# A change to a kernel

A Trainium2 kernel in raw Bass. Each change is traced through the code before it is run; then its result is given, and at the end why.

## The inputs

From the reference program:

~~~python
D_MODEL = 1024
BATCH = 1
SEQ = 256
DEPTH = 1
SC_WIDTH = D_MODEL
CONV_K = 3
GMLP_WIDTH = D_MODEL
GMLP_GROUPS = 8
GMLP_GROUP_DIM = GMLP_WIDTH // GMLP_GROUPS
CHUNK = 128
N_EXPERTS = 32
TOP_K = 4
D_FF = D_MODEL
SWIGLU_LIMIT = 7.0
SWIGLU_ALPHA = 1.702
MOE_BLOCK = 256
NORM_EPS = 1e-6
D_IN = 3 * SC_WIDTH + 2 * GMLP_WIDTH + 2 * D_MODEL
kernel_name = "hybrid_conv_gmlp_moe_adaln_trunk"
_drawn_inputs = setup_inputs
def setup_inputs(seed: int = 0) -> dict:
    key = jax.random.key(seed)
    ks = jax.random.split(key, 19)
    def nrm(k, shape, std):
        return jax.random.normal(k, shape, jnp.float32) * std
    return {
        "x": nrm(ks[0], (BATCH, SEQ, D_MODEL), 1.0),
        "c": nrm(ks[1], (BATCH, D_MODEL), 1.0),
        "w_ada": nrm(ks[2], (DEPTH, D_MODEL, 6 * D_MODEL), 0.5 * D_MODEL ** -0.5),
        "b_ada": nrm(ks[3], (DEPTH, 6 * D_MODEL), 0.1),
        "norm_mix_g": 1.0 + nrm(ks[4], (DEPTH, D_MODEL), 0.05),
        "w_in": nrm(ks[5], (DEPTH, D_MODEL, D_IN), D_MODEL ** -0.5),
        "conv_w": nrm(ks[6], (DEPTH, CONV_K, SC_WIDTH), CONV_K ** -0.5),
        "w_spatial": nrm(ks[7], (DEPTH, GMLP_GROUPS, CHUNK, CHUNK), CHUNK ** -0.5),
        "b_spatial": 1.0 + nrm(ks[8], (DEPTH, GMLP_GROUPS, CHUNK), 0.1),
        "ln_v_g": 1.0 + nrm(ks[9], (DEPTH, GMLP_WIDTH), 0.05),
        "w_out": nrm(ks[10], (DEPTH, D_MODEL, D_MODEL), D_MODEL ** -0.5),
        "norm_ffn_g": 1.0 + nrm(ks[11], (DEPTH, D_MODEL), 0.05),
        "router_w": nrm(ks[12], (DEPTH, D_MODEL, N_EXPERTS), D_MODEL ** -0.5),
        "router_b": nrm(ks[13], (DEPTH, N_EXPERTS), 0.01),
        "w_gate_up": nrm(ks[14], (DEPTH, N_EXPERTS, D_MODEL, 2 * D_FF), D_MODEL ** -0.5),
        "b_gate_up": nrm(ks[15], (DEPTH, N_EXPERTS, 2 * D_FF), 0.02),
        "w_down": nrm(ks[16], (DEPTH, N_EXPERTS, D_FF, D_MODEL), D_FF ** -0.5),
        "b_down": nrm(ks[17], (DEPTH, N_EXPERTS, D_MODEL), 0.02),
        "final_norm_g": 1.0 + nrm(ks[18], (D_MODEL,), 0.05),
    }
def setup_inputs(seed=0):
    import zlib
    import numpy as np
    out = dict(_drawn_inputs(seed))
    spreads = {}
    factors = {'b_spatial': 3.601, 'ln_v_g': 6.097, 'router_b': 11.754, 'b_gate_up': 8.0, 'b_down': 8.0}
    for name, (base, spread) in spreads.items():
        noise = np.random.default_rng([zlib.crc32(name.encode()), seed]).standard_normal(out[name].shape)
        drawn = base * np.exp(spread * noise) if base else spread * noise
        out[name] = __import__('jax').numpy.asarray(drawn.astype(out[name].dtype))
    for name, factor in factors.items():
        out[name] = (out[name] * factor).astype(out[name].dtype)
    return out
~~~

## The kernel

This version passes the check below. Parts that the changes do not touch are left out, as marked.

~~~python
import concourse.bass as bass
from concourse import mybir
from contextlib import ExitStack
def hybrid_trunk(nc, x_in, c_in, w_ada, b_ada, norm_mix_g, w_in, conv_w, w_spatial, b_spatial, ln_v_g,
                 w_out, norm_ffn_g, router_w, router_b, w_gate_up, b_gate_up, w_down, b_down,
                 final_norm_g, out):
    f32r = mybir.dt.float32r
    f32, i32, u32, bf16 = mybir.dt.float32, mybir.dt.int32, mybir.dt.uint32, mybir.dt.bfloat16
    ALU, ACT, AX = mybir.AluOpType, mybir.ActivationFunctionType, mybir.AxisListType
    ds = bass.ds
    P = 128
    DEPTH, D, D_IN = w_in.shape
    T = x_in.shape[1]
    E = router_w.shape[2]
    FF = w_down.shape[2]
    NG = w_spatial.shape[1]
    TOP_K = 4
    LIMIT, ALPHA, EPS = 7.0, 1.702, 1e-6
    TA = T // P
    KT = D // P
    HALF = 512
    NH = D // HALF
    CAP = 32
    MAXR = T // CAP
    NQ = P // CAP
    QC = D // NQ
# ... lines 27 to 29 left out
    QW = HALF // P
    assert DEPTH == 1 and T == 2 * P and D == 2 * HALF and FF == D and NG == KT and E == 32
    SC_X, SC_B, SC_C, U_, V_, GATE_A, GATE_B = range(7)
# ... lines 33 to 37 left out
    SPLITS = 2
# ... lines 39 to 45 left out
    split_units = [n for n, u in enumerate(units) if u[0] != "ada"]
# ... lines 47 to 50 left out
    with ctx:
        def sb(name, shape, dt=f32):
            return ctx.enter_context(nc.sbuf_tensor(name, shape, dt))
        def sem(name):
            return ctx.enter_context(nc.semaphore(name))
# ... lines 56 to 69 left out
        hT = sb("hT", [P, KT, T])
        mT = sb("mT", [P, KT, T])
        x_sb = sb("x_sb", [P, TA, D])
        HV = sb("HV", [P, TA, D])
        mod = sb("mod", [P, 3, HALF])
        EW = sb("EW", [P, 3 * HALF])
        b_gu = sb("b_gu", [P, HALF])
        ident = sb("ident", [P, P])
        iota = sb("iota", [P, CAP])
        pos = sb("pos", [P, TA, E])
        wts = sb("wts", [P, TA, E])
        cols = sb("cols", [P, 5 * KT])
        stat = sb("stat", [P, 64])
# ... lines 83 to 85 left out
        accA = tmp[:, 0:D].rearrange("p (t n) -> p t n", n=T)
        accB = tmp[:, D:2 * D].rearrange("p (t n) -> p t n", n=T)
        accC = tmp[:, 2 * D:3 * D].rearrange("p (t n) -> p t n", n=T)
        ws_nat = tmp[:, 0:D].rearrange("p (g s) -> p g s", g=NG)
        bs_all = tmp[:, 3 * D:4 * D].rearrange("p (g t) -> p g t", g=NG)
# ... lines 91 to 98 stand in the diff
        rb = late[:, 7 * P + E:7 * P + 2 * E]
        cT = late[:, 7 * P + 2 * E:7 * P + 2 * E + KT]
        shm = late[:, 7 * P + 2 * E + KT:7 * P + 2 * E + 2 * KT]
        scm = late[:, 7 * P + 2 * E + 2 * KT:7 * P + 2 * E + 3 * KT]
        sig = late[:, 8 * P:8 * P + HALF]
        stmp = late[:, 8 * P + HALF:8 * P + 2 * HALF]
        junk = [tmp[:, D:2 * D], tmp[:, 2 * D:3 * D]]
# ... lines 106 to 123 stand in the diff
            return slot(n, 2).rearrange("p (k n) -> p k n", k=KT)[:, rows_, :]
        PAIRS = SLOTS // 2
        GATE, UP, DOWN = range(3)
        TURN = PAIRS
# ... lines 128 to 134 left out
        S = work[:, 0:256].rearrange("p (a s) -> p a s", a=TA)
        Sw = work[:, 256:512].rearrange("p (a s) -> p a s", a=TA)
        SwT = work[:, 512:512 + T]
        hg = work[:, 768:768 + QC]
        hTg = work[:, 1024:1024 + QC].rearrange("p (q s) -> p q s", q=KQ)
        actT = work[:, 1280:1280 + QC].rearrange("p (q s) -> p q s", q=KQ)
        wts4 = work[:, 1280:1280 + TA * P].rearrange("p (a n) -> p a n", a=TA)
        sel = work[:, 1536:1536 + P].rearrange("p (j s) -> p j s", j=4)
        work2 = hT[:, :, :].rearrange("p k t -> p (k t)")
        yw = work2[:, 0:QC]
        yr = work2[:, QC:2 * QC]
        yp = work2[:, 2 * QC:2 * QC + PARTS * QC // 2].bitcast(bf16).rearrange("p (m n) -> p m n", m=PARTS)
        ST = work2[:, 4 * QC:4 * QC + T // 2].bitcast(bf16)
        gs, sg, ua = EW[:, 0:QC], EW[:, HALF:HALF + QC], EW[:, 2 * HALF:2 * HALF + QC]
        gfin = slot(block_slot(3 * (E - 2) + UP))[:, 0:D]
# ... lines 150 to 155 stand in the diff
        s_slot = [sem(f"s_slot{n}") for n in range(RING)]
        ada_used = sem("ada_used"); split_h = sem("split_h"); split_l = sem("split_l")
        c_ident = sem("c_ident"); c_iota = sem("c_iota"); c_late = sem("c_late"); pool_step = sem("pool_step")
        ws_masked = sem("ws_masked")
        dve_step = sem("dve_step")
        act_step = sem("act_step")
# ... lines 162 to 170 left out
        sec_act = sem("sec_act")
        sec_dve = sem("sec_dve")
        sp_done = sem("sp_done"); sp_used = sem("sp_used"); m_sum = sem("m_sum"); mh_ready = sem("mh_ready"); m_ready = sem("m_ready")
        hh_ready = sem("hh_ready"); hl_ready = sem("hl_ready")
# ... lines 175 to 181 stand in the diff
        wT_ready = sem("wT_ready"); table_ready = sem("table_ready"); y_zero = sem("y_zero"); pos_moved = sem("pos_moved"); over_ready = sem("over_ready")
        y_open = sem("y_open"); dn_zero = sem("dn_zero"); yw_ready = sem("yw_ready"); st_ready = sem("st_ready"); y_cut = sem("y_cut"); y_rest = sem("y_rest")
        s_block = [[sem(f"s_block{r}{q}") for q in range(4)] for r in range(PAIRS)]
        s_ready = sem("s_ready"); sw_ready = sem("sw_ready"); sel_ready = sem("sel_ready")
        gathered = sem("gathered"); hg_ready = sem("hg_ready"); hTg_done = sem("hTg_done")
# ... lines 187 to 196 left out
        out_v = w_out[0].rearrange("(k p) n -> p k n", p=P)
        gu_v = w_gate_up[0].rearrange("e (q k p) n -> e q p k n", k=2, p=P)
        dn_v = w_down[0].rearrange("e (q k p) n -> e q p k n", k=2, p=P)
        SS, VAR, STD, RST = 0, 4, 6, 8
# ... lines 201 to 206 stand in the diff
            return dve_order.index((h, s, b)) + 1
        act_order = [(h, s, b) for h in range(NH) for s in SECTIONS if s in (SC_C, GATE_A, U_, GATE_B) for b in range(2)]
        def act_bank(h, s, b):
            return act_order.index((h, s, b)) + 1
# ... lines 211 to 219 left out
        def part_of(t, c):
            k = KT // SPLITS
# ... lines 222 to 224 left out
        def _(sp):
            sp.dma_start(rows[4 * KT:5 * KT, :], c_in[0].rearrange("(k p) -> k p", p=P)).then_inc(s_rows, 16)
            sp.dma_start(rows[0:KT, :], norm_mix_g[0].rearrange("(k p) -> k p", p=P)).then_inc(s_rows, 16)
            sp.dma_start(rows[KT:4 * KT, :], conv_w[0].rearrange("j (k p) -> (j k) p", p=P)).then_inc(s_rows, 16)
            sp.dma_start(x_sb[:, :, :], x_in[0].rearrange("(a p) n -> p a n", p=P)).then_inc(s_x, 16)
            for n, (kind, s, h) in enumerate(units):
                if n >= RING:
                    m = n - RING
                    if m in ada_units:
                        sp.wait_ge(ada_used, ada_units.index(m) + 1)
                    else:
                        sp.wait_ge(split_l, SPLITS * (split_units.index(m) + 1))
# ... lines 237 to 243 left out
                if n == split_units[0]:
                    k = KT // SPLITS
                    sp.dma_start(dst[:, 0:k, :], src[:, 0:k, :]).then_inc(s_first, 16)
                    sp.dma_start(dst[:, k:KT, :], src[:, k:KT, :]).then_inc(s_slot[n % RING], 16)
                else:
                    sp.dma_start(dst, src).then_inc(s_slot[n % RING], 16)
                if n == split_units[1]:
                    sp.dma_start(ws_nat, w_spatial[0].rearrange("g t s -> t g s")).then_inc(s_ws, 16)
                    sp.dma_start(bs_all, b_spatial[0].partition_broadcast(P)).then_inc(s_bs, 16)
                    sp.dma_start(lng, ln_v_g[0].partition_broadcast(P)).then_inc(s_lng, 16)
                if n == split_units[3]:
                    for j in range(4):
                        sp.dma_start(mod[32 * j:32 * j + 32, 1:3, :], ba[j][1:3].partition_broadcast(32)).then_inc(s_bada_rest, 16)
                if n == split_units[5]:
                    gf = norm_ffn_g[0].rearrange("(j n) -> j n", j=NH)
                    for j in range(NH):
                        sp.dma_start(gffn[32 * j:32 * j + 32, :], gf[j].partition_broadcast(32)).then_inc(s_gffn, 16)
                    sp.dma_start(rw, router_w[0].rearrange("(k p) e -> p k e", p=P)).then_inc(s_rw, 16)
                    sp.dma_start(rb, router_b[0].partition_broadcast(P)).then_inc(s_rw, 16)
                    sp.dma_start(b_gu[:, :], b_gate_up[0].rearrange("e (j n) -> (e j) n", j=4)).then_inc(s_bgu, 16)
                    sp.wait_ge(cols_ready, 1)
                    sp.dma_start(b_dn[0:E, :], b_down[0]).then_inc(s_bdn, 16)
            def load(b, e, qs=range(4)):
                src = (gu_v[e, :, :, :, 0:FF], gu_v[e, :, :, :, FF:2 * FF], dn_v[e, :, :, :, :])[b % 3]
# ... lines 268 to 278 stand in the diff
            load(2, 0, (2, 3))
            load(3, 1, (0, 1))
            sp.wait_ge(mix_done, TA * NH)
            load(3, 1, (2, 3))
            load(4, 1)
            sp.wait_ge(table_ready, 1)
            load(1, 0, (3,))
            with sp.Fori(0, TURNS) as i:
                for b in range(PAIRS, PAIRS + 3 * TURN):
                    sp.wait_ge(released, 3 * TURN * i + b - PAIRS + 1)
                    load(b, TURN * i + b // 3)
            b = 3 * E - 1
            sp.wait_ge(released, b - PAIRS + 1)
            load(b, E - 1)
            sp.wait_ge(released, 3 * (E - 2) + UP + 1)
            sp.dma_start(gfin, final_norm_g[:].partition_broadcast(P)).then_inc(s_gfin, 16)
            for a in range(TA):
                sp.wait_ge(o_ready, NH * (a + 1))
                sp.dma_start(out[0, a * P:(a + 1) * P, :], x_sb[:, a, :]).then_inc(s_out, 16)
            sp.wait_ge(s_out, 16 * TA)
# ... lines 299 to 336 left out
        def _(act):
            A = nc.scalar.activation
            for j in range(4):
                act.dma_start(mod[32 * j:32 * j + 32, 0, :], ba[j][0].partition_broadcast(32)).then_inc(s_bada, 16)
            act.wait_ge(s_x, 16)
            for a in range(TA):
                A(junk[a], x_sb[:, a, :], ACT.Square, accum_out=stat[:, SS + a:SS + a + 1]).then_inc(x_sq, 1)
            act.wait_ge(x_var, 1)
            A(stat[:, STD:STD + TA], stat[:, VAR:VAR + TA], ACT.Sqrt).then_inc(x_std, 1)
            act.wait_ge(cols_ready, 1)
            A(cT, cols[:, 4 * KT:5 * KT], ACT.Silu).then_inc(silu_done, 1)
            def split_high(j, cs=range(SPLITS)):
                n = split_units[j]
                src = raw_slot(n).rearrange("p (k n) -> p k n", k=KT)
                for c in cs:
# ... lines 352 to 357 left out
                    A(part_of(wh[j % 2], c), part_of(src, c), ACT.Copy).then_inc(split_h, 1)
# ... lines 359 to 361 left out
            for k in range(KT // 2, KT):
                A(hf[:, k, :], B[k // 2][:, T * (k % 2):T * (k % 2) + T], ACT.Identity,
                  scale=scm[:, k:k + 1], bias=shm[:, k:k + 1]).then_inc(hT_act, 1)
            act.wait_ge(hT_dve, KT // 2)
            A(part_of(hh, 0), part_of(hf, 0), ACT.Copy).then_inc(hh_ready, 1)
            act.wait_ge(hT_act, KT // 2)
            A(part_of(hh, 1), part_of(hf, 1), ACT.Copy).then_inc(hh_ready, 1)
            split_high(0, (1,))
            split_high(1)
            for h in range(NH):
                split_high(2 + h)
                for a in range(TA):
                    act.wait_ge(v_done, NH * h + a + 1)
                    A(HV[:, a, h * HALF:(h + 1) * HALF], B[4 + 2 * h + a][:, :], ACT.Gelu,
                      accum_out=stat[:, VS + 2 * a + h:VS + 2 * a + h + 1]).then_inc(v_gelu, 1)
            act.wait_ge(v_mu, 1)
            for a in range(TA):
                A(junk[a], HV[:, a, :], ACT.Square, bias=stat[:, NMU + a:NMU + a + 1],
                  accum_out=stat[:, VSS + a:VSS + a + 1]).then_inc(v_sq, 1)
            act.wait_ge(v_var, 1)
            A(stat[:, VSTD:VSTD + TA], stat[:, VVAR:VVAR + TA], ACT.Sqrt).then_inc(v_std, 1)
            def m_high(h, b):
                act.wait_ge(m_sum, 2 * h + b + 1)
                A(mh[:, 4 * h + 2 * b:4 * h + 2 * b + 2, :], accB[:, 2 * b:2 * b + 2, :], ACT.Copy).then_inc(mh_ready, 1)
            for h in range(NH):
                for n, s in enumerate(SECTIONS):
                    for b in range(2):
# ... lines 389 to 397 left out
                        if s == SC_C:
# ... lines 399 to 402 left out
                            A(accA[:, 2 * b:2 * b + 2, :], bank.rearrange("p (t n) -> p t n", n=T), ACT.Copy).then_inc(sec_act, 1)
                        elif s == U_:
                            if h > 0:
                                act.wait_ge(m_sum, 2 * (h - 1) + b + 1)
                            A(accC[:, 2 * b:2 * b + 2, :], bank.rearrange("p (t n) -> p t n", n=T), ACT.Gelu).then_inc(sec_act, 1)
                        else:
# ... lines 409 to 413 left out
                                act.wait_ge(sec_dve, dve_bank(h, GATE_A, 1) if b == 0 else dve_bank(h, GATE_B, 0))
                            A(sig, bank, ACT.Sigmoid).then_inc(sec_act, 1)
                m_high(h, 1)
# ... lines 417 to 442 stand in the diff
                n = act.snap(rnd, min_val=0, max_val=ALL_ROUNDS)
                act.wait_ge(gmin_ready, n + 1)
                A(sg, gs, ACT.Sigmoid, scale=ALPHA).then_inc(sig_ready, 1)
                if not last:
                    act.wait_ge(gathered, n + 2)
                    A(hg, Db[:, 0:QC], ACT.Copy).then_inc(hg_ready, 1)
                act.wait_ge(actT_done, n + 1)
                A(actT, Xb[:, 0:QC].rearrange("p (q s) -> p q s", q=KQ), ACT.Copy).then_inc(actT_ready, 1)
                act.wait_ge(swT_done, n + 1)
                A(SwT, Ub[:, 0:T], ACT.Copy, accum_out=stat[:, WSL:WSL + 1]).then_inc(swT_ready, 1)
                act.wait_ge(down_done, n + 1)
                act.wait_ge(swT_ready, n + 2)
                A(yw, Db[:, 0:QC], ACT.Copy, scale=stat[:, WSL:WSL + 1]).then_inc(yw_ready, 1)
                act.reg_add(rnd, rnd, 1)
            def expert(e, last=False):
                more = act.value_load(rounds[0:1, ds(e, 1)], min_val=0, max_val=MAXR - 1)
# ... lines 459 to 462 left out
            act.wait_ge(table_ready, 1)
# ... lines 464 to 468 left out
            for h in range(NH):
                act.wait_ge(gf_done, h + 1)
                A(HV[:, 0, h * HALF:(h + 1) * HALF], B[4 + h][:, :], ACT.Copy).then_inc(gf_sb, 1)
            for n in range(TA * NH):
                act.wait_ge(x3_ready, n + 1)
                a, h = n // NH, n % NH
                A(EW[:, HALF * (n % 2):HALF * (n % 2) + HALF], x_sb[:, a, h * HALF:(h + 1) * HALF], ACT.Square,
                  accum_out=stat[:, SS3 + 2 * a + h:SS3 + 2 * a + h + 1]).then_inc(x3_sq, 1)
                act.wait_ge(x3_sq, n + 1)
                if n % NH == NH - 1:
                    act.wait_ge(x3_var, a + 1)
                    A(stat[:, STD3 + a:STD3 + a + 1], stat[:, VAR3 + a:VAR3 + a + 1], ACT.Sqrt).then_inc(x3_std, 1)
        @block.vector
        def _(dve):
            V = nc.vector
            steps = [0]
            def step(ins):
                steps[0] += 1
                ins.then_inc(dve_step, 1)
                dve.wait_ge(dve_step, steps[0])
            dve.wait_ge(x_sq, TA)
            V.tensor_scalar(stat[:, VAR:VAR + TA], stat[:, SS:SS + TA], 1.0 / D, EPS, ALU.mult, ALU.add).then_inc(x_var, 1)
            dve.wait_ge(x_std, 1)
            step(V.reciprocal(stat[:, RST:RST + TA], stat[:, STD:STD + TA]))
            for a in range(TA):
                V.tensor_scalar(HV[:, a, :], x_sb[:, a, :], stat[:, RST + a:RST + a + 1], None, ALU.mult).then_inc(xn_ready, 1)
# ... lines 495 to 497 left out
            V.tensor_copy(cond, cT.unsqueeze(2).broadcast_to([P, KT, 32])).then_inc(cond_ready, 1)
            def add_bias(i):
# ... lines 500 to 504 left out
                V.tensor_tensor(mod[:, i, :], B[7][:, :], mod[:, i, :], ALU.add).then_inc(mod_ready, 1)
# ... lines 506 to 510 left out
            V.scalar_tensor_tensor(scm.rearrange("p (j q) -> p j q", j=NH), mt[:, 2:4, :, 0], 1.0,
                                   cols[:, 0:KT].rearrange("p (j q) -> p j q", j=NH), ALU.add, ALU.mult).then_inc(scale_ready, 1)
# ... lines 513 to 534 left out
            V.tensor_scalar(stat[:, NMU:NMU + TA], stat[:, NMU:NMU + TA], -1.0 / D, None, ALU.mult).then_inc(v_mu, 1)
            dve.wait_ge(v_sq, TA)
            V.tensor_scalar(stat[:, VVAR:VVAR + TA], stat[:, VSS:VSS + TA], 1.0 / D, EPS, ALU.mult, ALU.add).then_inc(v_var, 1)
# ... lines 538 to 540 left out
            for a in range(TA):
                step(V.tensor_scalar(HV[:, a, :], HV[:, a, :], stat[:, NMU + a:NMU + a + 1],
                                     stat[:, VRST + a:VRST + a + 1], ALU.add, ALU.mult))
                V.tensor_tensor(HV[:, a, :], HV[:, a, :], lng, ALU.mult).then_inc(v_ready, 1)
# ... lines 545 to 551 left out
            for h in range(NH):
                for n, s in enumerate(SECTIONS):
                    for b in range(2):
# ... lines 555 to 561 left out
                        if s == SC_X:
# ... lines 563 to 566 left out
                            V.tensor_tensor(accA[:, two, :], accA[:, two, :], bank, ALU.mult).then_inc(sec_dve, 1)
# ... lines 568 to 574 left out
                        elif s == SC_B:
                            dve.wait_ge(sec_done, m + 1)
                            V.tensor_tensor(accB[:, two, :], accB[:, two, :], bank, ALU.mult).then_inc(sec_dve, 1)
                            dve.wait_ge(sec_dve, dve_bank(h, s, b))
                        elif s == GATE_A:
                            dve.wait_ge(sec_act, act_bank(h, s, b))
                            V.tensor_tensor(accB[:, two, :], accB[:, two, :], tiles(sig), ALU.mult).then_inc(sec_dve, 1)
                        elif s == U_:
                            c = 2 * h + b
                            dve.wait_ge(sp_done, c + 1)
                            bias = bs_all[:, 4 * h + 2 * b:4 * h + 2 * b + 2, :].unsqueeze(2).broadcast_to([P, 2, TA, P])
                            V.tensor_tensor(stmp.rearrange("p (t a n) -> p t a n", t=2, a=TA),
                                            B[6][:, :].rearrange("p (t a n) -> p t a n", t=2, a=TA), bias, ALU.add).then_inc(sp_used, 1)
                            dve.wait_ge(sp_used, c + 1)
                            dve.wait_ge(sec_act, act_bank(h, s, b))
                            step(V.tensor_tensor(accC[:, two, :], accC[:, two, :], tiles(stmp), ALU.mult))
                        elif s == GATE_B:
                            dve.wait_ge(sec_act, act_bank(h, s, b))
                            V.tensor_tensor(accC[:, two, :], accC[:, two, :], tiles(sig), ALU.mult).then_inc(sec_dve, 1)
                            dve.wait_ge(sec_dve, dve_bank(h, s, b))
                            V.tensor_tensor(accB[:, two, :], accB[:, two, :], accC[:, two, :], ALU.add).then_inc(m_sum, 1)
                    if s == U_:
# ... lines 597 to 637 stand in the diff
            for a in range(TA):
                step(V.max_index(topi[:, a, :], top[:, a, :], logits[:, a, :]))
            step(V.tensor_copy(topf, topi))
            oh = onehot.rearrange("p (a j) e -> p a j e", a=TA)
            for a in range(TA):
# ... lines 643 to 663 stand in the diff
                                    pos[:, a, ds(e, 1)], None, ALU.is_equal).then_inc(s_ready, 1)
            def select_weighted(e):
                for a in range(TA):
                    V.tensor_scalar(Sw[:, a, :].rearrange("p (g s) -> p g s", g=NQ), iota[:, :].unsqueeze(1).broadcast_to([P, NQ, CAP]),
                                    pos[:, a, ds(e, 1)], wts[:, a, ds(e, 1)], ALU.is_equal, ALU.mult).then_inc(sw_ready, 1)
            def select_bias(e):
                V.tensor_copy(sel, ident[:, ds(4 * e, 4)].unsqueeze(2).broadcast_to([P, 4, CAP])).then_inc(sel_ready, 1)
# ... lines 671 to 677 stand in the diff
            select_weighted(0)
            select_bias(0)
            dve.wait_ge(hTg_done, 1)
            V.tensor_copy(hTg, G[:, 0:QC].rearrange("p (q s) -> p q s", q=KQ)).then_inc(hTg_ready, 1)
            rnd = dve.alloc_register("dve_round")
            dve.reg_mov(rnd, 0)
            dve.wait_ge(table_ready, 1)
            def one_round(e, follower, last=False):
                n = dve.snap(rnd, min_val=0, max_val=ALL_ROUNDS)
                if not last:
                    dve.wait_ge(sw_ready, TA * n + TA)
                    V.tensor_scalar(pos[:, :, ds(e, 1)], pos[:, :, ds(e, 1)], -float(CAP), None, ALU.add).then_inc(pos_moved, 1)
                    dve.wait_ge(gathered, n + 1)
# ... lines 691 to 693 left out
                V.tensor_scalar(gs, G[:, 0:QC], LIMIT, None, ALU.min).then_inc(gmin_ready, 1)
                dve.wait_ge(sig_ready, n + 1)
                V.tensor_tensor(gs, gs, sg, ALU.mult).then_inc(gs_ready, 1)
                dve.wait_ge(up_done, n + 1)
                V.tensor_scalar(ua, Ub[:, 0:QC], LIMIT, -LIMIT, ALU.min, ALU.max).then_inc(clip_done, 1)
                dve.wait_ge(gs_ready, n + 1)
                dve.wait_ge(clip_done, n + 1)
                V.scalar_tensor_tensor(ua, ua, 1.0, gs, ALU.add, ALU.mult).then_inc(act_ready, 1)
                if not last:
                    dve.wait_ge(hTg_done, n + 2)
                    V.tensor_copy(hTg, G[:, 0:QC].rearrange("p (q s) -> p q s", q=KQ)).then_inc(hTg_ready, 1)
# ... lines 705 to 731 left out
            for a in range(TA):
                for g in range(NQ):
                    cs = slice(g * QC, (g + 1) * QC)
                    dve.wait_ge(gf_sb, NH if a else g * QC // HALF + 1)
                    step(V.tensor_tensor(HV[:, 1, cs], Yb[g][:, a * QC:(a + 1) * QC], HV[:, 0, cs], ALU.mult))
                    ins = V.tensor_tensor(x_sb[:, a, cs], x_sb[:, a, cs], HV[:, 1, cs], ALU.add)
# ... lines 738 to 742 left out
            for a in range(TA):
# ... lines 744 to 750 left out
                for h in range(NH):
                    cs = slice(h * HALF, (h + 1) * HALF)
# ... lines 753 to 755 left out
        def _(pe):
            M = nc.tensor.matmul
            TR = nc.tensor.transpose
            def arrived(n):
                pe.wait_ge(s_slot[n % RING], 16 * (n // RING + 1))
            def split_ready(j, k):
                if k % (KT // SPLITS) == 0:
                    pe.wait_ge(split_l, SPLITS * j + k // (KT // SPLITS) + 1)
# ... lines 764 to 769 left out
            TR(B[6][:, 0:5 * KT], rows, ident[0:5 * KT, 0:5 * KT]).then_inc(rowsT_done, 1)
# ... lines 771 to 797 left out
            for h in range(NH):
                if h == 0:
                    pe.wait_ge(scale_ready, 1)
                for c in range(SPLITS):
                    if h == 0:
                        pe.wait_ge(hl_ready, c + 1)
                    for a in range(TA):
# ... lines 805 to 808 left out
                        if c == SPLITS - 1:
                            t.then_inc(v_done, 1)
            pe.wait_ge(ws_masked, 1)
            for g in range(NG):
                t = TR(B[2 + g // 4][:, P * (g % 4):P * (g % 4) + P], ws_nat[:, g, :], ident[:, :])
            t.then_inc(wsT_done, 1)
            def spatial(c):
                if c == 0:
                    pe.wait_ge(v_ready, TA)
                    pe.wait_ge(v_gelu, TA * NH)
                else:
                    pe.wait_ge(sp_used, c)
                for g in (2 * c, 2 * c + 1):
                    for a in range(TA):
                        o = T * (g % 2) + P * a
                        t = M(B[6][:, o:o + P], HV[:, a, g * P:(g + 1) * P], wsT[:, g, :], start=True, stop=True)
                t.then_inc(sp_done, 1)
            for h in range(NH):
# ... lines 827 to 834 stand in the diff
                        if m >= 4 and m < 6:
                            pe.wait_ge(v_gelu, m - 3)
                        if m >= 6:
                            m0 = m - 6
# ... lines 839 to 843 left out
                        for tt in range(2):
                            for k in range(KT):
                                split_ready(j, k)
                                cs = slice(P * (2 * b + tt), P * (2 * b + tt) + P)
# ... lines 848 to 857 stand in the diff
            for h in range(NH):
                j = NH + NS * NH + h
                for ks in (range(0, KT - 2), range(KT - 2, KT)):
                    for a in range(TA):
                        for k in ks:
                            if h + a == 0 and k % 2 == 0:
                                pe.wait_ge(m_ready, k // 2 + 1)
                            split_ready(j, k)
                            ts = slice(a * P, (a + 1) * P)
                            t = product(B[TA * h + a][:, :], k, (mh[:, k, ts], ml[:, k, ts]), (wh[j % 2][:, k, :], wl[j % 2][:, k, :]))
                        if ks[-1] == KT - 1:
# ... lines 869 to 910 stand in the diff
                        t = M(Db[CAP * g:CAP * g + CAP, 0:QC], S[:, a, CAP * g:CAP * g + CAP], HV[:, a, g * QC:(g + 1) * QC],
                              start=(a == 0), stop=(a == TA - 1))
                t.then_inc(gathered, 1)
            def turn(dst, src, signal):
                for q in range(KQ):
                    t = TR(dst[:, P * q:P * q + P], src[:, P * q:P * q + P], ident[:, :])
                t.then_inc(signal, 1)
            def open_sum(g):
# ... lines 919 to 940 stand in the diff
            pe.reg_mov(rnd, 0)
            def stream(dst, src, b, uses, first):
                for k in range(KT):
                    if k % 2 == 0:
                        pe.wait_ge(s_block[b % PAIRS][k // 2], 16 * uses)
                    for g in range(NQ):
                        t = M(dst[CAP * g:CAP * g + CAP, 0:QC], src[:, k % KQ, CAP * (k // KQ):CAP * (k // KQ) + CAP],
                              w_half(block_slot(b), k)[:, g * QC:(g + 1) * QC], start=(first and k == 0), stop=(k == KT - 1))
                return t
            def bias(dst, j0):
                ts = [M(dst[CAP * g:CAP * g + CAP, 0:QC], sel[:, j0 + g // 2, :], b_gu[:, QC * (g % 2):QC * (g % 2) + QC],
                        start=True, stop=False) for g in range(NQ)]
                return ts[0]
            def scatter():
                for a in range(TA):
                    for m in range(PARTS):
                        for g in range(NQ):
                            rows_ = slice(CAP * g, CAP * g + CAP)
# ... lines 959 to 961 left out
            def one_round(e, b, turns, done, last=False):
# ... lines 963 to 967 left out
                stream(G, hTg, b + GATE, uses[GATE], False).then_inc(gate_done, 1)
# ... lines 969 to 973 left out
                if not last:
                    pe.wait_ge(yw_ready, n + 1)
                    pe.wait_ge(s_ready, TA * n + 2 * TA)
# ... lines 977 to 984 left out
                if not last:
                    pe.wait_ge(hg_ready, n + 2)
# ... lines 987 to 992 left out
                stream(Db, actT, b + DOWN, uses[DOWN], True).then_inc(down_done, 1)
# ... lines 994 to 1034 left out
~~~

## The check

Each version is built for the chip and then run in the instruction-level simulator with its race detector on. The run must end, and the outputs must be finite and agree with the reference within bounds. A version can fail by a data race, a semaphore race, a deadlock, NaN or inf, wrong values, a read of memory that it has not written, or a refusal by the build. The simulator fills memory that was never written with NaN and refuses most reads of bytes that still belong to an earlier tile.

## Change 1, to the kernel above

~~~diff
--- before.py
+++ after.py
@@ -91,8 +91,8 @@
         wsT = tmp[:, 4 * D:5 * D].rearrange("p (g t) -> p g t", g=NG)
         lng = tmp[:, 5 * D:6 * D]
         late = tmp[:, 6 * D:8 * D]
-        below = late[:, 0:P]
-        ones = late[:, P:2 * P]
+        below = late[:, 0:P // 2].bitcast(bf16)
+        ones = late[:, P:P + P // 2].bitcast(bf16)
         rw = late[:, 3 * P:3 * P + KT * E].rearrange("p (k e) -> p k e", k=KT)
         cond = late[:, 5 * P:5 * P + KT * 32].rearrange("p (k r) -> p k r", k=KT)
         stack = late[:, 7 * P:7 * P + E]
@@ -106,18 +106,21 @@
         hf = tmp[:, D:3 * D].rearrange("p (k t) -> p k t", t=T)
         rows = EW[0:5 * KT, HALF:HALF + P]
         gffn = EW[0:64, 2 * HALF:3 * HALF]
+        gffn_all = EW[:, 2 * HALF:3 * HALF]
+        gate = [sig, stmp]
         b_dn = EW[:, 0:2 * HALF]
         part = EW[:, 2 * HALF:2 * HALF + T]
         wT = EW[:, 2 * HALF + T:2 * HALF + 2 * T]
         onehot = mod[:, 0, 0:8 * E].rearrange("p (n e) -> p n e", e=E)
         logits = mod[:, 0, 8 * E:10 * E].rearrange("p (a e) -> p a e", a=TA)
-        mask = mod[:, 0, 10 * E:12 * E].rearrange("p (a e) -> p a e", a=TA)
+        mask = mod[:, 0, 10 * E:11 * E].bitcast(bf16).rearrange("p (a e) -> p a e", a=TA)
         top = mod[:, 0, 12 * E:12 * E + 16].rearrange("p (a j) -> p a j", a=TA)
         topi = mod[:, 0, 12 * E + 16:12 * E + 32].bitcast(u32).rearrange("p (a j) -> p a j", a=TA)
         topf = mod[:, 0, 12 * E + 32:12 * E + 48].rearrange("p (a j) -> p a j", a=TA)
         topw = mod[:, 0, 12 * E + 48:12 * E + 56].rearrange("p (a j) -> p a j", a=TA)
         negm = mod[:, 0, 12 * E + 56:12 * E + 58]
         esum = mod[:, 0, 12 * E + 58:12 * E + 60]
+        shl = mod[:, 0, 12 * E + 64:13 * E + 64]
         over = mod[0:1, 0, 0:E * (MAXR - 1)].rearrange("p (e m) -> p e m", e=E)
         nover = mod[0:1, 0, E * (MAXR - 1):E * MAXR]
         def w_half(n, rows_):
@@ -150,6 +153,7 @@
         B = [ctx.enter_context(nc.psum_tensor(f"B{n}", [P, HALF], f32)) for n in range(8)]
         Yb = B[0:NQ]
         G, Ub, Db, Xb = B[4], B[5], B[6], B[7]
+        ranks = B[4][:, 0:3 * E]
         s_x = sem("s_x"); s_rows = sem("s_rows"); s_bada = sem("s_bada"); s_bada_rest = sem("s_bada_rest"); s_first = sem("s_first"); s_gffn = sem("s_gffn")
         s_ws = sem("s_ws"); s_bs = sem("s_bs"); s_lng = sem("s_lng"); s_rw = sem("s_rw")
         s_bgu = sem("s_bgu"); s_bdn = sem("s_bdn"); s_gfin = sem("s_gfin"); s_out = sem("s_out")
@@ -175,7 +179,7 @@
         mix_done = sem("mix_done"); gm_done = sem("gm_done"); gm_sb = sem("gm_sb")
         x2_ready = sem("x2_ready"); xs_ready = sem("xs_ready"); x2_sq = sem("x2_sq"); x2_var = sem("x2_var"); x2_std = sem("x2_std")
         fs_row = sem("fs_row"); fs_done = sem("fs_done"); fh_done = sem("fh_done")
-        h2_ready = sem("h2_ready"); h2T_done = sem("h2T_done"); h2T_act = sem("h2T_act"); h2T_dve = sem("h2T_dve")
+        fhT_done = sem("fhT_done"); fhT_ready = sem("fhT_ready"); shl_done = sem("shl_done"); shl_ready = sem("shl_ready"); h2_ready = sem("h2_ready"); h2T_done = sem("h2T_done"); h2T_act = sem("h2T_act"); h2T_dve = sem("h2T_dve")
         part_done = sem("part_done"); part_ready = sem("part_ready"); lg_done = sem("lg_done")
         top_ready = sem("top_ready"); exp_done = sem("exp_done"); mask_ready = sem("mask_ready")
         wts_ready = sem("wts_ready"); rank_done = sem("rank_done"); wT_done = sem("wT_done")
@@ -201,6 +205,7 @@
         VS, NMU, VSS, VVAR, VSTD, VRST = 10, 14, 16, 18, 20, 22
         SS2, VAR2, STD2, RST2 = 24, 30, 32, 34
         SS3, VAR3, STD3, RST3 = 36, 42, 44, 46
+        WARM = 49
         WSL = 48
         dve_order = [(h, s, b) for h in range(NH) for s in SECTIONS if s not in (SC_C, U_) for b in range(2)]
         def dve_bank(h, s, b):
@@ -268,11 +273,14 @@
                 for q in qs:
                     sp.dma_start(w_half(block_slot(b), slice(2 * q, 2 * q + 2)), src[q]).then_inc(s_block[b % PAIRS][q], 16)
             assert [n % RING for n in (NU - 3, NU - 2, NU - 1)] == [1, 2, 0]
+            sp.wait_ge(split_l, SPLITS * (len(split_units) - 2))
+            load(0, 0, (2, 3))
+            sp.wait_ge(sp_done, NG // 2)
+            load(1, 0, (2,))
             sp.wait_ge(split_l, SPLITS * (len(split_units) - 1))
-            load(0, 0, (2, 3))
             load(2, 0, (0, 1))
             sp.wait_ge(m_ready, NH * 2)
-            load(1, 0, (0, 1, 2))
+            load(1, 0, (0, 1))
             sp.wait_ge(split_l, SPLITS * len(split_units))
             load(0, 0, (0, 1))
             sp.wait_ge(mix_done, TA)
@@ -417,26 +425,32 @@
             split_high(len(split_units) - 1)
             for h in range(NH):
                 act.wait_ge(gm_done, h + 1)
-                A(HV[:, 0, h * HALF:(h + 1) * HALF], B[4 + h][:, :], ACT.Copy).then_inc(gm_sb, 1)
+                A(gate[h], B[4 + h][:, :], ACT.Copy).then_inc(gm_sb, 1)
+            A(stat[:, WARM:WARM + 1], stat[:, VVAR:VVAR + 1], ACT.Sqrt).then_inc(act_step, 1)
             for n in range(TA * NH):
                 act.wait_ge(x2_ready, n + 1)
                 a, h = n % TA, n // TA
-                A(sig if n % 2 else stmp, x_sb[:, a, h * HALF:(h + 1) * HALF], ACT.Square,
+                A(gffn_all, x_sb[:, a, h * HALF:(h + 1) * HALF], ACT.Square,
                   accum_out=stat[:, SS2 + 2 * a + h:SS2 + 2 * a + h + 1]).then_inc(x2_sq, 1)
                 act.wait_ge(x2_sq, n + 1)
+                if n == TA - 1:
+                    act.wait_ge(h2T_done, 1)
+                    for b in (0, 1):
+                        A(hT[:, 2 * b:2 * b + 2, :], B[b][:, :].rearrange("p (k t) -> p k t", t=T), ACT.Copy).then_inc(h2T_act, 1)
             act.wait_ge(x2_var, 1)
             A(stat[:, STD2:STD2 + TA], stat[:, VAR2:VAR2 + TA], ACT.Sqrt).then_inc(x2_std, 1)
             act.wait_ge(h2T_done, 2)
-            for b in (2, 3):
-                A(hT[:, 2 * b:2 * b + 2, :], B[b][:, :].rearrange("p (k t) -> p k t", t=T), ACT.Copy).then_inc(h2T_act, 1)
+            A(hT[:, 6:8, :], B[3][:, :].rearrange("p (k t) -> p k t", t=T), ACT.Copy).then_inc(h2T_act, 1)
+            act.wait_ge(part_done, 1)
+            A(part, B[6][:, 0:T], ACT.Copy).then_inc(part_ready, 1)
             act.wait_ge(top_ready, 1)
             for a in range(TA):
                 A(topw[:, a, :], top[:, a, 0:TOP_K], ACT.Exp, bias=negm[:, a:a + 1],
                   accum_out=esum[:, a:a + 1]).then_inc(exp_done, 1)
+            act.wait_ge(gathered, 1)
+            A(hg, Db[:, 0:QC], ACT.Copy).then_inc(hg_ready, 1)
             act.wait_ge(wT_done, 1)
             A(wT, B[7][:, 0:T], ACT.Copy).then_inc(wT_ready, 1)
-            act.wait_ge(gathered, 1)
-            A(hg, Db[:, 0:QC], ACT.Copy).then_inc(hg_ready, 1)
             rnd = act.alloc_register("act_round")
             act.reg_mov(rnd, 0)
             def one_round(last=False):
@@ -597,41 +611,45 @@
                         add_bias(1 + h)
                 m_low(h, 1)
             split_low(len(split_units) - 1)
+            dve.wait_ge(fhT_done, 1)
+            st_ = B[6][:, :].rearrange("p (q j r) -> p j q r", q=QW, j=4)
+            V.tensor_copy(shm.rearrange("p (j q) -> p j q", j=NH), st_[:, 2:4, :, 0]).then_inc(fhT_ready, 1)
             dve.wait_ge(s_gffn, 16 * NH)
             dve.wait_ge(mod_ready, 3)
             V.scalar_tensor_tensor(mod[0:64, 2, :], mod[0:64, 2, :], 1.0, gffn, ALU.add, ALU.mult).then_inc(fs_row, 1)
+            dve.wait_ge(fs_row, 1)
             for n in range(TA * NH):
                 a, h = n % TA, n // TA
                 cs = slice(h * HALF, (h + 1) * HALF)
                 dve.wait_ge(mix_done, n + 1)
                 dve.wait_ge(gm_sb, h + 1)
-                step(V.tensor_tensor(HV[:, 1, cs], B[n][:, :], HV[:, 0, cs], ALU.mult))
-                V.tensor_tensor(x_sb[:, a, cs], x_sb[:, a, cs], HV[:, 1, cs], ALU.add).then_inc(x2_ready, 1)
+                step(V.tensor_tensor(HV[:, a, cs], B[n][:, :], gate[h], ALU.mult))
+                V.tensor_tensor(x_sb[:, a, cs], x_sb[:, a, cs], HV[:, a, cs], ALU.add).then_inc(x2_ready, 1)
                 dve.wait_ge(x2_ready, n + 1)
-                if a == TA - 1:
-                    dve.wait_ge(fs_done, h + 1)
-                    for a2 in range(TA):
-                        V.tensor_tensor(HV[:, a2, cs], x_sb[:, a2, cs], B[6 + h][:, :], ALU.mult).then_inc(xs_ready, 1)
+                dve.wait_ge(fs_done, h + 1)
+                V.tensor_tensor(HV[:, a, cs], x_sb[:, a, cs], B[6 + h][:, :], ALU.mult).then_inc(xs_ready, 1)
+                if n == TA - 1:
+                    dve.wait_ge(shl_done, 1)
+                    V.tensor_tensor(shl, B[6][:, T + TA * E:T + TA * E + E], rb, ALU.add).then_inc(shl_ready, 1)
             dve.wait_ge(x2_sq, TA * NH)
             step(V.tensor_tensor(stat[:, VAR2:VAR2 + TA], stat[:, SS2:SS2 + 4:2], stat[:, SS2 + 1:SS2 + 4:2], ALU.add))
             V.tensor_scalar(stat[:, VAR2:VAR2 + TA], stat[:, VAR2:VAR2 + TA], 1.0 / D, EPS, ALU.mult, ALU.add).then_inc(x2_var, 1)
+            dve.wait_ge(h2T_done, 2)
+            V.tensor_copy(hT[:, 4:6, :], B[2][:, :].rearrange("p (k t) -> p k t", t=T)).then_inc(h2T_dve, 1)
             dve.wait_ge(x2_std, 1)
             step(V.reciprocal(stat[:, RST2:RST2 + TA], stat[:, STD2:STD2 + TA]))
-            for h in range(NH):
+            def h_norm(h, a):
                 cs = slice(h * HALF, (h + 1) * HALF)
                 dve.wait_ge(fh_done, h + 1)
-                for a in range(TA):
-                    dve.wait_ge(xs_ready, TA * h + a + 1)
-                    V.scalar_tensor_tensor(HV[:, a, cs], HV[:, a, cs], stat[:, RST2 + a:RST2 + a + 1], B[4 + h][:, :], ALU.mult, ALU.add).then_inc(h2_ready, 1)
-            dve.wait_ge(h2T_done, 1)
-            for b in (0, 1):
-                V.tensor_copy(hT[:, 2 * b:2 * b + 2, :], B[b][:, :].rearrange("p (k t) -> p k t", t=T)).then_inc(h2T_dve, 1)
-            dve.wait_ge(part_done, 1)
-            V.tensor_copy(part, B[4][:, 0:T]).then_inc(part_ready, 1)
+                V.scalar_tensor_tensor(HV[:, a, cs], HV[:, a, cs], stat[:, RST2 + a:RST2 + a + 1], B[4 + h][:, :], ALU.mult, ALU.add).then_inc(h2_ready, 1)
+            h_norm(0, 0)
+            h_norm(0, 1)
+            h_norm(1, 0)
+            dve.wait_ge(shl_ready, 1)
             dve.wait_ge(lg_done, 1)
-            dve.wait_ge(s_rw, 32)
-            step(V.tensor_tensor(logits, B[5][:, 0:TA * E].rearrange("p (a e) -> p a e", a=TA),
-                                 rb.unsqueeze(1).broadcast_to([P, TA, E]), ALU.add))
+            for a in range(TA):
+                step(V.scalar_tensor_tensor(logits[:, a, :], B[6][:, T + a * E:T + (a + 1) * E], stat[:, RST2 + a:RST2 + a + 1],
+                                            shl, ALU.mult, ALU.add))
             for a in range(TA):
                 step(V.max(top[:, a, :], logits[:, a, :]))
             V.tensor_scalar(negm, top[:, :, 0], -1.0, None, ALU.mult).then_inc(top_ready, 1)
@@ -643,21 +661,17 @@
                 step(V.tensor_tensor(oh[:, a], iota[:, 0:E].unsqueeze(1).broadcast_to([P, TOP_K, E]),
                                      topf[:, a, 0:TOP_K].unsqueeze(2).broadcast_to([P, TOP_K, E]), ALU.is_equal))
             for a in range(TA):
-                V.tensor_reduce(mask[:, a, :], oh[:, a].rearrange("p j e -> p e j"), AX.X, ALU.add).then_inc(mask_ready, 1)
+                V.tensor_reduce(mask[:, a, :], oh[:, a].rearrange("p j e -> p e j"), AX.X, ALU.max).then_inc(mask_ready, 1)
+            h_norm(1, 1)
             dve.wait_ge(exp_done, TA)
             dve.wait_ge(mask_ready, TA)
             step(V.reciprocal(esum, esum))
             step(V.tensor_tensor(topw, topw, esum.unsqueeze(2).broadcast_to([P, TA, TOP_K]), ALU.mult))
             for a in range(TA):
                 step(V.tensor_tensor(oh[:, a], oh[:, a], topw[:, a, :].unsqueeze(2).broadcast_to([P, TOP_K, E]), ALU.mult))
-            for a in range(TA):
-                V.tensor_reduce(wts[:, a, :], oh[:, a].rearrange("p j e -> p e j"), AX.X, ALU.add).then_inc(wts_ready, 1)
-            dve.wait_ge(wts_ready, TA)
-            V.tensor_copy(wts4.rearrange("p a (r e) -> p a r e", e=E), wts[:, :, :].unsqueeze(2).broadcast_to([P, TA, P // E, E])).then_inc(wts_ready, 1)
             dve.wait_ge(rank_done, 1)
-            step(V.scalar_tensor_tensor(pos[:, :, :], B[6][:, 0:TA * E].rearrange("p (a e) -> p a e", a=TA), 1.0, mask, ALU.add, ALU.mult))
+            step(V.scalar_tensor_tensor(pos[:, :, :], ranks[:, 0:TA * E].rearrange("p (a e) -> p a e", a=TA), 1.0, mask, ALU.add, ALU.mult))
             step(V.tensor_scalar(pos[:, :, :], pos[:, :, :], -1.0, None, ALU.add))
-            dve.wait_ge(wts_ready, TA)
             def select(e):
                 for a in range(TA):
                     V.tensor_scalar(S[:, a, :].rearrange("p (g s) -> p g s", g=NQ), iota[:, :].unsqueeze(1).broadcast_to([P, NQ, CAP]),
@@ -671,7 +685,11 @@
             dve.wait_ge(c_iota, 1)
             dve.wait_ge(c_ident, 1)
             select(0)
-            step(V.scalar_tensor_tensor(over, B[6][0:1, TA * E:TA * E + E].unsqueeze(2).broadcast_to([1, E, MAXR - 1]), 1.0 / CAP,
+            for a in range(TA):
+                V.tensor_reduce(wts[:, a, :], oh[:, a].rearrange("p j e -> p e j"), AX.X, ALU.add).then_inc(wts_ready, 1)
+            dve.wait_ge(wts_ready, TA)
+            V.tensor_copy(wts4.rearrange("p a (r e) -> p a r e", e=E), wts[:, :, :].unsqueeze(2).broadcast_to([P, TA, P // E, E])).then_inc(wts_ready, 1)
+            step(V.scalar_tensor_tensor(over, ranks[0:1, TA * E:TA * E + E].unsqueeze(2).broadcast_to([1, E, MAXR - 1]), 1.0 / CAP,
                                         iota[0:1, 1:MAXR].unsqueeze(1).broadcast_to([1, E, MAXR - 1]), ALU.mult, ALU.is_gt))
             step(V.tensor_reduce(nover, over, AX.X, ALU.add))
             V.tensor_copy(rounds[:, :], nover).then_inc(table_ready, 1)
@@ -827,8 +845,8 @@
                 for i, s in enumerate(SECTIONS):
                     j = NH + NS * h + i
                     for b in range(2):
-                        if s == U_:
-                            spatial(2 * h + b)
+                        if s == U_ and b == 0:
+                            spatial(2 * h)
                         m = 2 * (NS * h + i) + b
                         if m == 2:
                             pe.wait_ge(wsT_ready, 2)
@@ -848,10 +866,22 @@
                                 t = product(B[m % 6][:, T * tt:T * tt + T], k, (wh[j % 2][:, k, cs], wl[j % 2][:, k, cs]),
                                             (hh[:, k, :], hl[:, k, :]))
                         t.then_inc(sec_done, 1)
+                    if s == U_:
+                        spatial(2 * h + 1)
                     if i < 4:
                         modulation(1 + h, i)
             def spread(dst, i, j, signal):
                 M(dst[:, :], ident[:, 32 * j:32 * j + 1].broadcast_to([P, P]), mod[:, i, :], start=True, stop=True).then_inc(signal, 1)
+            def turn_x(a, ks):
+                for k in ks:
+                    c = T * (k % 2) + P * a
+                    t = TR(B[k // 2][:, c:c + P], HV[:, a, k * P:(k + 1) * P], ident[:, :])
+                return t
+            def route(ks):
+                for k in ks:
+                    j = k % 4
+                    t = M(B[6][32 * j:32 * j + 32, 0:T], rw[:, k, :], hT[:, k, :], start=(k < 4), stop=(k >= 4))
+                return t
             pe.wait_ge(c_late, 1)
             pe.wait_ge(mod_ready, 2)
             pe.wait_ge(sec_act, act_bank(NH - 1, GATE_A, 1))
@@ -869,42 +899,52 @@
                             t.then_inc(mix_done, 1)
                     if h == 0 and ks[0] == 0:
                         pe.wait_ge(sec_act, act_bank(NH - 1, GATE_B, 1))
-                        pe.wait_ge(sp_used, NG // 2)
                         for i in range(NH):
                             spread(B[4 + i], 1, i, gm_done)
+                        pe.wait_ge(sp_used, NG // 2)
+                        for q in range(QW):
+                            t = TR(B[6][:, P * q:P * q + P], mod[:, 1, P * q:P * q + P], ident[:, :])
+                        t.then_inc(fhT_done, 1)
+                    if h == NH - 1 and ks[0] == 0:
+                        pe.wait_ge(xs_ready, TA)
+                        for a in range(TA):
+                            t = turn_x(a, range(KT // 2))
+                        t.then_inc(h2T_done, 1)
+                        pe.wait_ge(s_rw, 32)
+                        for k in range(KT):
+                            t = M(B[6][:, T + TA * E:T + TA * E + E], shm[:, k:k + 1].broadcast_to([P, P]), rw[:, k, :],
+                                  start=(k == 0), stop=(k == KT - 1))
+                        t.then_inc(shl_done, 1)
                 if h == 0:
                     pe.wait_ge(fs_row, 1)
+                    pe.wait_ge(fhT_ready, 1)
                     for i in range(NH):
                         spread(B[6 + i], 2, i, fs_done)
                     pe.wait_ge(gm_sb, NH)
                     for i in range(NH):
                         spread(B[4 + i], 1, 2 + i, fh_done)
-            pe.wait_ge(x2_ready, TA * NH)
-            for k in range(KT):
-                pe.wait_ge(h2_ready, TA if k < KT // 2 else TA * NH)
-                for a in range(TA):
-                    c = T * (k % 2) + P * a
-                    t = TR(B[k // 2][:, c:c + P], HV[:, a, k * P:(k + 1) * P], ident[:, :])
-                if k % 4 == 3:
-                    t.then_inc(h2T_done, 1)
-            pe.wait_ge(s_rw, 32)
-            pe.wait_ge(h2T_dve, 2)
-            for k in range(KT):
-                if k == 4:
-                    pe.wait_ge(h2T_act, 2)
-                j = k % 4
-                t = M(B[4][32 * j:32 * j + 32, 0:T], rw[:, k, :], hT[:, k, :], start=(k < 4), stop=(k >= 4))
-            t.then_inc(part_done, 1)
+            pe.wait_ge(h2T_act, 2)
+            pe.wait_ge(shl_ready, 1)
+            route(range(0, 4))
+            for a in range(TA):
+                pe.wait_ge(xs_ready, TA + a + 1)
+                t = turn_x(a, range(KT // 2, KT))
+            t.then_inc(h2T_done, 1)
+            pe.wait_ge(h2T_dve, 1)
+            route((4, 5))
+            pe.wait_ge(h2T_act, 3)
+            route((6, 7)).then_inc(part_done, 1)
             pe.wait_ge(part_ready, 1)
             for a in range(TA):
-                t = M(B[5][:, a * E:(a + 1) * E], part[:, a * P:(a + 1) * P], stack, start=True, stop=True)
+                t = M(B[6][:, T + a * E:T + (a + 1) * E], part[:, a * P:(a + 1) * P], stack, start=True, stop=True)
             t.then_inc(lg_done, 1)
             pe.wait_ge(mask_ready, TA)
-            M(B[6][:, 0:E], below, mask[:, 0, :], start=True, stop=True)
-            M(B[6][:, E:2 * E], below, mask[:, 1, :], start=True, stop=False)
-            M(B[6][:, E:2 * E], ones, mask[:, 0, :], start=False, stop=True)
-            M(B[6][:, 2 * E:3 * E], ones, mask[:, 0, :], start=True, stop=False)
-            M(B[6][:, 2 * E:3 * E], ones, mask[:, 1, :], start=False, stop=True).then_inc(rank_done, 1)
+            pe.wait_ge(h2_ready, TA)
+            M(ranks[:, 0:E], below, mask[:, 0, :], start=True, stop=True)
+            M(ranks[:, E:2 * E], below, mask[:, 1, :], start=True, stop=False)
+            M(ranks[:, E:2 * E], ones, mask[:, 0, :], start=False, stop=True)
+            M(ranks[:, 2 * E:3 * E], ones, mask[:, 0, :], start=True, stop=False)
+            M(ranks[:, 2 * E:3 * E], ones, mask[:, 1, :], start=False, stop=True).then_inc(rank_done, 1)
             def gather():
                 for a in range(TA):
                     for g in range(NQ):
@@ -919,22 +959,21 @@
                 for a in range(TA):
                     M(Yb[g][:, a * QC:(a + 1) * QC], wT[:, a * P:(a + 1) * P], b_dn[:, g * QC:(g + 1) * QC],
                       start=(a == 0), stop=True, skip_group_check=True)
+            pe.wait_ge(s_ready, TA)
+            pe.wait_ge(h2_ready, TA * NH)
+            gather()
             pe.wait_ge(wts_ready, TA + 1)
             for a in range(TA):
                 t = TR(B[7][:, a * P:(a + 1) * P], wts4[:, a, :], ident[:, :])
             t.then_inc(wT_done, 1)
+            pe.wait_ge(hg_ready, 1)
+            pe.wait_ge(table_ready, 1)
+            turn(G, hg, hTg_done)
             pe.wait_ge(wT_ready, 1)
             pe.wait_ge(s_bdn, 16)
             pe.wait_ge(dn_zero, 1)
-            open_sum(0)
-            open_sum(1)
-            pe.wait_ge(table_ready, 1)
-            pe.wait_ge(s_ready, TA)
-            gather()
-            open_sum(2)
-            pe.wait_ge(hg_ready, 1)
-            turn(G, hg, hTg_done)
-            open_sum(3)
+            for g in range(NQ):
+                open_sum(g)
             pe.wait_ge(y_zero, 2)
             pe.wait_ge(s_bgu, 16)
             rnd = pe.alloc_register("pe_round")
~~~

### Trace

1. The hunks, in diff order.
- `below`, `ones`, `mask` become bf16 views. `gffn_all`, `gate`, `shl`, `ranks` (B[4] columns 0:96) and `WARM`=49 are new names.
- New semaphores: `fhT_done`, `fhT_ready`, `shl_done`, `shl_ready`.
- SP: `load(0,0,(2,3))` moves earlier, and `load(1,0,(2,))` is gated by `sp_done` 4.
- ACT: gate copies go to `sig`/`stmp`, a warm Sqrt is added, squares go to `gffn_all`, `hT` copies come from B[0], B[1], B[3], `part` comes from B[6], and `hg` moves before `wT`.
- DVE: `shm` is refilled from B[6], products go to `HV[:, a, cs]`, `shl` is added, `hT` is copied from B[2], logits use `RST2` and `shl`, the mask uses max, and the `wts` reduces move after `select(0)`.
- PE: `spatial(2h+1)` follows the U_ products. `turn_x` and `route` are new, and the transposes run partly inside the mix. Ranks go to B[4], and gather runs before the wT transposes.

2. Views. `late[:, 0:P // 2].bitcast(bf16)` is 64 words, or 128 bf16. The mask is `mod[:, 0, 10*E:11*E]`, 32 words and 64 bf16, equal to TA*E. The values are 0 and 1, and the max-reduce involves no accumulation. `shl` covers 448:480, past `esum` at 442:444 and below 512. The Pool lines that fill `below` and `ones` are left out. Nothing printed breaks here.

3. SP. Is block 1's piece 2 free at `sp_done` 4? From the late gating of piece 3 by `table_ready`, block 1 appears to lie over `tmp`, making piece 2 columns 4D:6D, `wsT` and `lng`. `wsT` is last read by `spatial(3)`, which raises `sp_done` to 4. `lng` is read before `v_ready`, and PE waits for that at c=0. For block 0's pieces 2 and 3, the assert puts unit NU-3 at slot 1, so a wait on all but two units fits. The slot layout itself is left out. No conflict appears.

4. Does moving `spatial(2h+1)` behind the U_ products deadlock? It waits `sp_used` 2h+1, which DVE raises in U_ b=0 after `sp_done` 2h+1, already issued. DVE at b=1 then waits `sp_done` 2h+2, which needs only U_'s own split and banks freed by m-6. There is no cycle.

5. Gate buffers. Can ACT overwrite `sig` and `stmp` before DVE's last read? `m_high(1,1)` has ACT wait `m_sum` 4, and DVE raises that after the GATE_B product and after the U_ product. Closed. `gffn_all` is written after `x2_ready` 1, and DVE waits `fs_row` 1 before that loop, so `gffn` has been read.

6. Shift row. PE waits `sp_used` 4, then transposes `mod[:, 1, :]` into B[6]. DVE takes `st_[:, 2:4, :, 0]`, giving channel (j-2)*512+128q+p, which is `shm` column (j q). PE waits `fhT_ready` before the spread into B[6]. The mapping and the reuse both hold.

7. DVE mix loop, n=0..3, a=n%2, h=n//2. n=0 reads B[0] and raises `xs_ready` to 1. n=1 reads B[1] and raises it to 2, then waits `shl_done`. n=2 (a=0, h=1) reads B[2] and raises it to 3. n=3 (a=1, h=1) reads B[3] in `step(V.tensor_tensor(HV[:, a, cs], B[n][:, :], gate[h], ALU.mult))` and raises it to 4.

8. First transposes. Inside h=1, PE waits `xs_ready` 2 and then runs `turn_x(a, range(KT // 2))` for both a. Its target is `B[k // 2]`, so k=0..3 writes B[0] and B[1]. Both have been read by count 2. B[6] columns 320:352 get the shift logits, and DVE's use of B[6] for h=0 is also finished by count 2. DVE waits `shl_done` at n=1, and PE goes on without needing n=2, so no deadlock.

9. Second transposes. The lines are `pe.wait_ge(xs_ready, TA + a + 1)` then `t = turn_x(a, range(KT // 2, KT))`. For a=0 the wait is 3. `turn_x(0, 4..7)` writes k=4,5 to B[2] columns 0:128 and 256:384, and k=6,7 to B[3] at the same columns. Does 3 cover DVE's read of B[3]? By step 7 count 3 means only n=2 has finished. The read of B[3] is the first instruction of n=3, issued after count 3.

10. Could another PE wait close it? The ones before it are `h2T_act` 2, produced by ACT after n=TA-1=1, and `shl_ready` 1, produced by DVE at the end of n=1. `route(range(0, 4))` adds none. `mix_done` 4 orders PE's product before DVE's read, but nothing orders DVE's read before PE's transpose. The `xs_ready` 4 wait comes only at a=1, after the a=0 transposes have been issued. ACT's part gives no order either, as `h2T_act` 2 comes after n=1.

11. Consequence. PE writes 256 columns of B[3] on all 128 partitions while DVE may be reading the same bank. The Trainium skill on PSUM says accesses by two engines to one bank and quadrant need a semaphore between them and that an overlap raises a collision error. The bytes themselves overlap too, so a late DVE read would take transposed values as mix output.

12. Remaining places. `h_norm` rewrites `HV` after DVE's `h2T_done` 2 wait, so the transposes are done. Ranks into B[4] wait `h2_ready` 2, after `h_norm(0, ...)` read B[4]. `turn(G, ...)` waits `table_ready`, after `over` read `ranks`. `over` overwrites `onehot` columns after `wts_ready` TA. Logits go to B[6] 256:320 after `part_ready`. These are ordered.

13. Weighing. The unordered pair in step 9 exists on every schedule, since no wait connects DVE's n=3 read of B[3] to PE's a=0 transposes of k=6,7. Wrong values would be only its secondary effect. No earlier build fault or deadlock was found in the printed lines. The forecast is a data race on B[3] between the PE transpose and the DVE multiply.

Verdict before the run: it fails with a data race (chance of passing: 4 in 100).

### Result

The version failed with a data race.

~~~text
PsumBankConflict: PSUM bank conflict (core 0): PE WRITE(B3) and the earlier DVE READ(B3) both use PSUM bank 3, partitions 0-31, and nothing orders them: the earlier instruction is DVE instruction #128 and engine PE is only synchronized with DVE instructions through #127.
Prior Instruction I-1526 : DVE TensorTensor wait:S[gm_sb]>=2 out=[dt.float32@HV_set+1536:[[2048, 128], [1, 512]]] in=[dt.float32@B3_set:[[512, 128], [1, 512]], dt.float32@tmp_set+7680:[[8192, 128], [1, 512]]] op=AluOpType.mult  update:S[dve_step]++1
Current Instruction I-4237 :  PE Matmult out=[dt.float32@B3_set:[[512, 128], [1, 128]]] in=[dt.float32@ident_set:[[128, 128], [1, 128]], dt.float32@HV_set+768:[[2048, 128], [1, 128]]] start_tensor_calc=True stop_tensor_calc=True is_transpose=True tile_size=(128, 128) tile_position=(0, 0) 
~~~

## Trying a fix

Step 9 found this: DVE #128 is the n=3 multiply reading `B3_set`, while PE's wait for `xs_ready` 3 reaches only #127. Its transpose reads `HV_set+768`, so a=0, k=6. B[3] needs count 4; k=4,5 write B[2], which count 3 covers.

~~~diff
--- before.py
+++ after.py
@@ -927,7 +927,9 @@
             pe.wait_ge(shl_ready, 1)
             route(range(0, 4))
-            for a in range(TA):
-                pe.wait_ge(xs_ready, TA + a + 1)
-                t = turn_x(a, range(KT // 2, KT))
+            pe.wait_ge(xs_ready, TA + 1)
+            turn_x(0, (4, 5))
+            pe.wait_ge(xs_ready, TA * NH)
+            turn_x(0, (6, 7))
+            t = turn_x(1, range(KT // 2, KT))
             t.then_inc(h2T_done, 1)
             pe.wait_ge(h2T_dve, 1)
~~~

Count 4 of `xs_ready` follows DVE's n=3 read of B[3], so every write there is now ordered, while the B[2] transposes for a=0 still start at count 3. DVE reaches count 4 without `h2T_done` 2, so no cycle arises, and the last transpose still signals it. The remaining risk is a later fault that this one hid, mainly in left-out lines such as those behind `dn_zero`. Chance of passing: 82 in 100.

The patched version passed the check.

The run confirms that count 4 before the a=0 transposes of k=6,7 clears the conflict, and that no other checked fault lay behind it; the patched version was not run on a chip. The patch cures the fault, with slightly more order than B[3] needs: count 4 is raised by the last DVE multiply of n=3, two DVE instructions after the one that reads B[3]. It gives up the overlap of those two transposes with DVE's n=3 work. The bank choice in `turn_x` is another place to mend: with one bank for each a, all a=0 transposes could start at count 3, but the copies into `hT` would have to follow the new layout.

## Why change 1 failed

The rule comes from the message and the Trainium skill on PSUM: two engines that use one bank and quadrant need a semaphore between them. A count covers the reads of a bank only if it is raised by the last of them or by an instruction ordered after it. Before change 1, `pe.wait_ge(x2_ready, TA * NH)` ordered all four reads ahead of any transpose. By that page an overlap on a chip raises a collision error and colliding readers mostly get wrong data (not run).

The trace in hindsight. The forecast of the trace was right. Steps 9 and 10 decided it, and both hold. Step 3 rests on left-out slot lines for blocks 0 and 1, and step 2 on the unseen Pool fill of `below` and `ones`; the failing result settles neither. The patched version leaves those lines alone and passed, so the check found no fault in them there.

To carry over. When PSUM writes are moved ahead of a wait for all consumers, list the banks each loop trip writes, and check that the waits made by then, on that trip or before it, cover the last use of every one of those banks by another engine.
